# A change to a kernel

A Trainium2 kernel in raw Bass for eight cores. Each change is traced through the code before it is run; then its result is given, and at the end why.

## The inputs

From the reference program:

~~~python
D_MODEL = 1024
BATCH = 1
SEQ = 1024
DEPTH = 1
N_MEM = 256
EPS = 1e-5
Q_BLOCK = 128
NEG = -1e30
DIFF_HEADS = 8
DIFF_HD = 64
DIFF_W = DIFF_HEADS * 2 * DIFF_HD
DIL_GROUPS = ((128, 1), (512, 4), (2048, 16))
DIL_HEADS = 4
DIL_HD = 128
DIL_W = len(DIL_GROUPS) * DIL_HEADS * DIL_HD
DIL_OUT = DIL_HEADS * DIL_HD
X_HEADS = 4
X_HD = D_MODEL // X_HEADS
D_FF = 2816
CONV_W = 3
IN_SIZES = (DIFF_W, DIFF_W, DIFF_W, DIL_W, DIL_W, DIL_W, 2 * D_MODEL)
N_IN = sum(IN_SIZES)
SPLIT_POINTS = tuple(sum(IN_SIZES[:i + 1]) for i in range(len(IN_SIZES) - 1))
kernel_name = "hybrid_diff_dilated_gated_block"
_drawn_inputs = setup_inputs
def setup_inputs(seed: int = 0) -> dict:
    key = jax.random.key(seed)
    ks = jax.random.split(key, 24)
    f32 = jnp.float32
    def w(k, fan_in, fan_out):
        return jax.random.normal(k, (DEPTH, fan_in, fan_out), f32) * fan_in ** -0.5
    def gain(k, shape):
        return 1.0 + 0.02 * jax.random.normal(k, shape, f32)
    return {
        "x": jax.random.normal(ks[0], (BATCH, SEQ, D_MODEL), f32),
        "mem": jax.random.normal(ks[1], (BATCH, N_MEM, D_MODEL), f32),
        "mix_norm_g": gain(ks[2], (DEPTH, D_MODEL)),
        "w_in": w(ks[3], D_MODEL, N_IN),
        "b_gate": 0.02 * jax.random.normal(ks[4], (DEPTH, 2 * D_MODEL), f32),
        "lam_q1": 0.1 * jax.random.normal(ks[5], (DEPTH, DIFF_HD), f32),
        "lam_k1": 0.1 * jax.random.normal(ks[6], (DEPTH, DIFF_HD), f32),
        "lam_q2": 0.1 * jax.random.normal(ks[7], (DEPTH, DIFF_HD), f32),
        "lam_k2": 0.1 * jax.random.normal(ks[8], (DEPTH, DIFF_HD), f32),
        "diff_subln_g": gain(ks[9], (DEPTH, 2 * DIFF_HD)),
        "w_branch_diff": w(ks[10], DIFF_W, D_MODEL),
        "w_branch_dil": w(ks[11], DIL_OUT, D_MODEL),
        "w_out": w(ks[12], D_MODEL, D_MODEL),
        "cross_norm_g": gain(ks[13], (DEPTH, D_MODEL)),
        "mem_norm_g": gain(ks[14], (DEPTH, D_MODEL)),
        "w_cq": w(ks[15], D_MODEL, D_MODEL),
        "w_ckv": w(ks[16], D_MODEL, 2 * D_MODEL),
        "w_co": w(ks[17], D_MODEL, D_MODEL),
        "ffn_norm_g": gain(ks[18], (DEPTH, D_MODEL)),
        "w_up": w(ks[19], D_MODEL, 2 * D_FF),
        "conv_w": jax.random.normal(ks[20], (DEPTH, CONV_W, D_FF), f32) * CONV_W ** -0.5,
        "conv_b": 0.02 * jax.random.normal(ks[21], (DEPTH, D_FF), f32),
        "w_down": w(ks[22], D_FF, D_MODEL),
        "final_norm_g": gain(ks[23], (D_MODEL,)),
    }
def setup_inputs(seed=0):
    import zlib
    import numpy as np
    out = dict(_drawn_inputs(seed))
    spreads = {}
    factors = {'mix_norm_g': 3.422,
     'b_gate': 8.0,
     'lam_q1': 8.0,
     'lam_k2': 3.228,
     'diff_subln_g': 5.628,
     'cross_norm_g': 8.0,
     'mem_norm_g': 8.0,
     'ffn_norm_g': 3.913,
     'conv_b': 5.384,
     'final_norm_g': 2.907}
    for name, (base, spread) in spreads.items():
        noise = np.random.default_rng([zlib.crc32(name.encode()), seed]).standard_normal(out[name].shape)
        drawn = base * np.exp(spread * noise) if base else spread * noise
        out[name] = __import__('jax').numpy.asarray(drawn.astype(out[name].dtype))
    for name, factor in factors.items():
        out[name] = (out[name] * factor).astype(out[name].dtype)
    return out
~~~

## The kernel

This version passes the check below. Parts that the changes do not touch are left out, as marked.

~~~python
import math
from contextlib import ExitStack
import numpy as np
import concourse.bass as bass
from concourse import mybir
ALU = mybir.AluOpType
ACT = mybir.ActivationFunctionType
AX_X = mybir.AxisListType.X
F32 = mybir.dt.float32
F32R = mybir.dt.float32r
CORES = 8
P = 128
D = 1024
S = 1024
MEM = 256
EPS = 1e-5
NK = D // P
HALF = 512
OWN = S // CORES
HALO = 2
Q = HALO + OWN
POS_Q = S - Q
POS_OWN = S - OWN
NB = S // P
DIFF_H = 8
DIL_H = 4
GROUPS = ((128, 1), (512, 4), (2048, 16))
# ... lines 28 to 30 left out
DIFF_SCALE = 64 ** -0.5
# ... lines 32 to 34 left out
DIL_FIRST = [max(0, POS_Q - w) for w, _ in GROUPS]
DIL_N = [S - p for p in DIL_FIRST]
# ... lines 37 to 40 left out
KEPT_KEYS = DIL_H * DIL_KEYS_1
# ... lines 42 to 64 left out
RAW = 5
SPLIT = 4
# ... lines 67 to 100 left out
C_MIX, C_CROSS, C_MEM, C_FFN = (NK * i for i in range(4))
C_GATE = 4 * NK
C_CONVW = C_GATE + 2 * NK
C_CONVB = C_CONVW + 3 * FF_T
C_SUB = C_CONVB + FF_T
# ... lines 106 to 112 stand in the diff
STAGED = 4
MEM_BANKS = 3
BY_ACT = 2
TURN_BLOCK = 32
PARTS = P // TURN_BLOCK
# ... lines 118 to 120 left out
def plan():
    fill, turned, done = {}, {}, {}
    def project(key, tile=None):
        fill[key] = len(fill)
        if tile is not None:
            done[tile] = len(fill)
    def turn(key):
        turned[key] = len(turned)
# ... lines 129 to 147 left out
    for h in range(DIL_H):
        project(("dv", h), dil_tile("v", 0, h))
        turn(("v1", h))
    for key in (("p1", 0), ("p1", 1), ("ph1",), ("pt", 0), ("pt", 1), ("pt", 2), ("ph", 2), ("pt", 3), ("ph", 3)):
        turn(key)
    for h in range(DIL_H):
        turn(("do", h))
    for h in range(DIFF_H):
        project(("k", h, 0))
        project(("q", h), diff_tile("q", h))
        project(("k", h, 1), diff_tile("k", h))
# ... lines 159 to 166 stand in the diff
    for j in range(2 * NK):
        project(("gate", j), W_GATE + j)
        if j == GATES_EARLY - 1:
            diff_turns(turn, DIFF_H - 1)
    for v in range(NK // 2):
        project(("br_dil", v), W_BR_DIL + v)
    for name, first in (("br_diff", W_BR_DIFF), ("out", W_OUT), ("cq", W_CQ), ("co", W_CO)):
        for v in range(NK // 2):
            done[first + 2 * v] = len(fill) + 1
            project((name, v), first + 2 * v + 1)
# ... lines 177 to 196 left out
FILL, TURN, DONE = plan()
def turn_banks():
    bank, before, last = {}, {}, {}
    for key, i in TURN.items():
        bank[key] = 0 if key[0] == "kt" else i % 2
        before[key] = last.get(bank[key])
        last[bank[key]] = key
# ... lines 204 to 206 left out
KEYS_NO = {key: i for i, key in enumerate(key for key in FILL if key[0] == "k")}
# ... lines 208 to 210 left out
def trunk_layer(nc, x, mem, w_stream, columns, ident, lambdas, final_gain, bias_diff, bias_diff_halo, bias_dil, bias_dil_halo, out):
# ... lines 212 to 214 left out
    with ExitStack() as ctx:
        def sb(name, shape, dt=F32, scope=ctx):
            return scope.enter_context(nc.sbuf_tensor(name, shape, dt))
        def sem(name):
            return ctx.enter_context(nc.semaphore(name))
        ps = ctx.enter_context(nc.psum_tensor("ps", [P, 8, HALF], F32))
        SC, TB, STAT = 2, 6, 7
        idn = sb("idn", [P, P])
# ... lines 223 to 225 left out
        small = sb("small", [P, 64])
        dl_small = sb("dl_small", [P, 32])
        o_all = sb("o_all", [P, DIFF_H + DIL_H, Q])
        o_halo = sb("o_halo", [P, DIFF_H, 2 * HALO])
        neglam, sub_gain = small[:, 0:1], small[:, 1:2]
# ... lines 231 to 238 stand in the diff
        mem_rt, x_rt, sub_rt = small[:, 34:36], small[:, 36:44], small[0:Q_TILE, 44:60]
        st_rt = [small[0:Q_TILE, 60:62], small[0:Q_TILE, 62:64]]
        fin_sum, fin_rt = small[:, 26:28], small[:, 6:7]
        def phase(*parts):
            with ExitStack() as scope:
                return [sb(p[0], p[1], p[2] if len(p) > 2 else F32, scope) for p in parts]
        ATTN = 16632
        early = (("attn", [P, ATTN]), ("raw", [P, RAW, NK, P]), ("w_hi", [P, SPLIT, NK, P], F32R),
# ... lines 247 to 254 stand in the diff
        dl_raw = [view(T_RAW[0], 4 * DIL_N[0]).rearrange("p (r n) -> p r n", r=4), view(T_RAW[1], DIL_N[1]), view(T_RAW[2], DIL_N[2])]
        dl_raw_h = view(T_RAW_HALO, DIL_KEYS)
        q_near = view(0, DIL_H * 5 * 32).rearrange("p (h r i) -> p h r i", h=DIL_H, r=5)
        dl_b23 = view(5122, 2 * 256).rearrange("p (g n) -> p g n", g=2)
        dl_u = [view(at, NK * DIL_H * Q).rearrange("p (k h q) -> p k h q", k=NK, h=DIL_H) for at in (0, 10352)]
# ... lines 260 to 270 left out
        dl_ph = view(14976, sum(DIL_HALO))
        dl_bh = view(15496, sum(DIL_HALO))
        dl_pT1 = view(14512, DIL_H * Q).rearrange("p (h q) -> p h q", h=DIL_H)
        dl_pT1b = view(15032, DIL_H * Q).rearrange("p (h q) -> p h q", h=DIL_H)
# ... lines 275 to 283 stand in the diff
        _, mn_f = phase(("gap0", [P, 10 * S]), ("mn_f", [P, NK, MEM]))
        assert 10 * S + 2 * NK * MEM <= ATTN
        sq_x, acc_x = [view(i * S, S) for i in range(2)], view(2 * S, S)
        to_keys = ATTN + RAW * D + 2 * SPLIT * D + 2 * NK * S + NK * Q + S
        _, k_rows = phase(("gap3", [P, to_keys + KEPT_KEYS]), ("k_rows", [P, KEPT_KEYS]))
# ... lines 289 to 314 left out
        const_in, cols_in, idn_in, const_ok, warm = sem("const_in"), sem("cols_in"), sem("idn_in"), sem("const_ok"), sem("warm")
# ... lines 316 to 319 left out
        k_rounded, k_ready, q_rounded = (sem(n) for n in ("k_rounded", "k_ready", "q_rounded"))
# ... lines 321 to 325 left out
        pj_ready, pj_free = sem("pj_ready"), sem("pj_free")
        pair_free = sem("pair_free")
        tb_full, tb_free = sem("tb_full"), sem("tb_free")
        mem_sq, mem_sum, mem_ss, mem_stat, mem_spread = (
            sem("mem_" + n) for n in ("sq", "sum", "ss", "stat", "spread"))
        mem_in = [sem(f"mem_in{i}") for i in range(3)]
        w_first = [sem(f"w_first{i}") for i in range(HALVED)]
        mem_rows, mem_scaled = sem("mem_rows"), sem("mem_scaled")
        mem_out, mem_back = sem("mem_out"), sem("mem_back")
        x_in = [sem(f"x_in{i}") for i in range(NK)]
        x_sq, x_acc, x_ss, x_ms, x_root, x_spread, x_rstd = (
            sem("x_" + n) for n in ("sq", "acc", "ss", "ms", "root", "spread", "rstd"))
        x_hi, x_lo, own_joined, own_normed = sem("x_hi"), sem("x_lo"), sem("own_joined"), sem("own_normed")
        lam_in, lam_dots, lam_exps, lam_ok = sem("lam_in"), sem("lam_dots"), sem("lam_exps"), sem("lam_ok")
        dil_table_in, diff_table_in = sem("dil_table_in"), sem("diff_table_in")
# ... lines 341 to 348 stand in the diff
        xg_ok, sq_ok, sq_added, st_ss, st_ms, st_root, st_spread, st_scaled = (
            sem(n) for n in ("xg_ok", "sq_ok", "sq_added", "st_ss", "st_ms", "st_root", "st_spread", "st_scaled"))
        qpad_ok, xs_max, xs_neg, xs_exp, xs_prob = (sem(n) for n in ("qpad_ok", "xs_max", "xs_neg", "xs_exp", "xs_prob"))
        xh_max, xh_exp, xh_rec, xh_prob = (sem(n) for n in ("xh_max", "xh_exp", "xh_rec", "xh_prob"))
        conv0, conv1, conv2, gelu_ok, m_ok, m_rounded, m_ready = (
            sem(n) for n in ("conv0", "conv1", "conv2", "gelu_ok", "m_ok", "m_rounded", "m_ready"))
        d_rounded, d_ready, down_done = sem("d_rounded"), sem("d_ready"), sem("down_done")
        gain_in, fin_sq, fin_stat, fin_done, fin_out = (
            sem(n) for n in ("gain_in", "fin_sq", "fin_stat", "fin_done", "fin_out"))
# ... lines 358 to 363 left out
        def pj(key, n, rows=P):
            return ps[0:rows, FILL[key] % (MEM_BANKS if key[0] in ("mk", "mv") else 2), 0:n]
# ... lines 366 to 383 left out
        def by_block(ap):
            return ap.rearrange("p (i c r) -> p r c i", c=2, r=4)
# ... lines 386 to 391 left out
        def rounded(i):
            if by_act(i):
                return w_rounded_act, i + 1
# ... lines 395 to 407 stand in the diff
        def _(sp):
            def fill_ring(i):
                kind, n = RING[i]
# ... lines 411 to 447 left out
            def load_tables():
# ... lines 449 to 451 left out
                for h in range(DIL_H):
                    rows = slice(32 * h, 32 * h + 32)
# ... lines 454 to 518 left out
        def _(pool):
            def split(n):
                i = SPLIT_NO[n]
                hi, lo = w_hi[:, i % SPLIT], w_lo[:, i % SPLIT]
                pool.wait_ge(*loaded(n))
                if not by_act(i):
# ... lines 525 to 528 left out
                    pool.tensor_scalar(hi, raw_tile(n), 1.0, 1.0, ALU.mult, ALU.mult).then_inc(w_rounded, 1)
                pool.wait_ge(*rounded(i))
                pool.tensor_tensor(lo, raw_tile(n), hi.bitcast(F32), ALU.subtract).then_inc(w_ready, 1)
            def root(means, mean_ok, value, signal):
                pool.wait_ge(mean_ok, value)
                pool.tensor_tensor(means, means, neg_half[0:means.shape[0], 0:means.shape[-1]],
# ... lines 535 to 546 stand in the diff
                    pool.memset(queries[:, :, 4, :].bitcast(F32), 0.0).then_inc(qpad_zero, 1)
            def dil_tables():
                pool.wait_ge(dil_table_in, 16 * 13)
# ... lines 550 to 605 left out
        def _(pe):
            def wait_bank(key):
                if key[0] in ("mk", "mv"):
                    if FILL[key] >= MEM_BANKS:
                        pe.wait_ge(pj_free, FILL[key] - MEM_BANKS + 1)
                elif key == ("dk", 0):
                    pe.wait_ge(pj_free, FILL[key])
                else:
                    pe.wait_ge(pj_free, FILL[key] - 1)
            def project(key, n, hi, lo, cols, between=()):
                place = SPLIT_NO[n] % SPLIT
                out_ap = pj(key, cols.stop - cols.start)
                if key[-1] == 0:
                    pe.wait_ge(*ready(SPLIT_NO[n]))
                wait_bank(key)
                for k in range(NK):
                    pe.matmul(out_ap, w_hi[:, place, k, :], hi[:, k, cols], start=(k == 0), stop=False)
                    pe.matmul(out_ap, w_hi[:, place, k, :], lo[:, k, cols], start=False, stop=False)
                    last = pe.matmul(out_ap, w_lo[:, place, k, :], hi[:, k, cols], start=False, stop=(k == NK - 1))
# ... lines 625 to 634 stand in the diff
                for k in range(NK):
                    last = pe.matmul(pj(key, Q), raw_tile(n)[:, k, :], h_own[:, k, :], start=(k == 0), stop=(k == NK - 1))
                last.then_inc(pj_ready, 1)
# ... lines 638 to 640 left out
            def turn(key, sources):
                wait_turn(key)
                at = 0
                for source in sources:
                    rows, cols = source.shape
# ... lines 646 to 648 left out
            def token_sums(b, squares, tiles, size):
                for c, first in enumerate(tiles):
                    for k in range(len(squares)):
                        tokens = first if isinstance(first, slice) else slice(first, first + size)
                        last = pe.matmul(ps[0:size, b, c:c + 1], squares[k][:, tokens], ones[:, 0:1],
                                         start=(k == 0), stop=(k == len(squares) - 1))
# ... lines 655 to 661 stand in the diff
                    wait_bank(key)
                if rows.stop == NK:
# ... lines 664 to 776 left out
            def near_scores():
                pe.wait_ge(pj_free, FILL["dq", 0, DIL_H - 1] + 1)
                pe.wait_ge(s_taken, 2)
                keys = [k_rows[:, h * DIL_KEYS_1:(h + 1) * DIL_KEYS_1] for h in range(DIL_H)]
# ... lines 781 to 802 left out
            def weigh(r):
                halo = 8 if r >= 2 else 0
# ... lines 805 to 817 left out
            def dil_out(h):
# ... lines 819 to 821 left out
                out_ap = bank(tb(key), Q)
# ... lines 823 to 832 left out
            def diff_steps(h):
                def difference(i):
                    pe.wait_ge(df_comb, h + 1)
                    turn(("a", h, i), [df_a[:, j * P:(j + 1) * P] for j in range(4 * i, 4 * i + 4)])
                return [lambda i=i: difference(i) for i in range(2)]
            def diff_out(h):
# ... lines 839 to 845 stand in the diff
                last.then_inc(tb_full, 1)
            pe.wait_ge(x_lo, NK)
# ... lines 848 to 888 left out
            project_own(("q", 0), diff_tile("q", 0))
            for h in range(DIL_H):
# ... lines 891 to 907 stand in the diff
                    wait_bank(key)
# ... lines 909 to 925 stand in the diff
                        for m in range(2):
                            rows = slice(64 * m, 64 * m + 64)
                            last = pe.matmul(bank(SC + 2 * m + i), q[rows, HALO:Q], k[rows, i * HALF:(i + 1) * HALF],
# ... lines 929 to 947 stand in the diff
                                             ones[:, 0:1], start=True, stop=True)
                    last.then_inc(sub_ss, 1)
                if j == GATES_EARLY + 6:
# ... lines 951 to 956 left out
            def wait_pair(key):
                if key[0] == "b" and key[1] < UP_RING:
                    pe.wait_ge(pair_free, max(i for i in range(N_PAIRS) if (i + SC) % PAIRS == key[1]) + 1)
# ... lines 960 to 1041 left out
            for kind, f in ff_order():
# ... lines 1043 to 1049 left out
                if kind == "down":
# ... lines 1051 to 1057 left out
                    for i in range(2):
# ... lines 1059 to 1061 left out
                        last = pe.matmul(bank(4 + i), m_lo[:, f % 3, :], d_hi[:, place, cols], start=False, stop=(f == FF_T - 1),
                                         skip_group_check=True)
# ... lines 1064 to 1068 left out
        def _(dve):
            def take(key, out_ap, rstd_row):
                dve.wait_ge(pj_ready, FILL[key] + 1)
                dve.tensor_tensor(out_ap, pj(key, rstd_row.shape[-1]), rstd_row, ALU.mult).then_inc(pj_free, 1)
# ... lines 1073 to 1087 stand in the diff
                if k == 0:
                    dve.tensor_copy(acc_x, sq_x[0]).then_inc(x_acc, 1)
                else:
                    dve.wait_ge(x_acc, k)
                    dve.tensor_tensor(acc_x, acc_x, sq_x[k % 2], ALU.add).then_inc(x_acc, 1)
            def low_x(k):
                dve.wait_ge(x_hi, k + 1)
                dve.wait_ge(x_sq, k + 1)
                hi, lo = (rows.rearrange("p (r c i) -> p r c i", r=4, c=2) for rows in (h_hi[:, k, :].bitcast(F32), h_lo[:, k, :]))
# ... lines 1097 to 1148 left out
            def take_query(g, h):
                key, queries = ("dq", g, h), dl_q[:, g - 1, h, :]
# ... lines 1151 to 1153 left out
                dve.tensor_scalar(queries[:, 0:HALO], pj(key, HALO), DIL_SCALE, None, ALU.mult).then_inc(pj_free, 1)
# ... lines 1155 to 1162 left out
            dve.tensor_scalar(sub_gain, col[:, C_SUB:C_SUB + 1], 1.0 - LAM_INIT, None, ALU.mult).then_inc(lam_ok, 1)
            dve.wait_ge(lam_exps, 1)
            dve.scalar_tensor_tensor(neglam, lam_exp[:, 1:2], -LAM_INIT, lam_exp[:, 0:1], ALU.add,
                                     ALU.subtract).then_inc(lam_ok, 1)
# ... lines 1167 to 1172 stand in the diff
                    heads = slice(64 * half, 64 * half + 64)
                    rows = pj(key, 2 * Q).rearrange("p (h q) -> p h q", h=2)
                    lo, hi = qp_lo[:, n % 2, :, heads], qp_hi[:, n % 2, :, heads].bitcast(F32)
# ... lines 1176 to 1179 left out
                    dve.tensor_tensor(lo[:, 4].rearrange("p (h i) -> p h i", h=2)[:, :, 0:HALO], rows[:, :, 0:HALO],
                                      hi[:, 4].rearrange("p (h i) -> p h i", h=2)[:, :, 0:HALO], ALU.subtract).then_inc(pj_free, 1)
# ... lines 1182 to 1232 left out
            def take_near_values(h):
# ... lines 1234 to 1237 left out
                rows = pj(key, DIL_KEYS_1).rearrange("p (b i) -> p b i", b=NB)
# ... lines 1239 to 1266 left out
            def take_weighed(r):
                halo = 8 if r >= 2 else 0
                for q in range(4):
# ... lines 1270 to 1274 left out
                    for c in range(2):
                        for j in range(2):
                            at = c * (192 + halo) + 32 * j
                            out_ap = dl_u[1][:, k, :, HALO:Q].rearrange("p k h (i s r) -> p r s k h i", s=4, r=4)[:, r, c + 2 * j]
# ... lines 1279 to 1284 left out
                    out_ap = dl_u[0][:, k, :, HALO:Q].rearrange("p k h (i r) -> p r k h i", r=4)[:, r]
                    dve.tensor_tensor(out_ap, sums[:, :, 64:192].rearrange("p k (h i) -> p k h i", h=DIL_H),
                                      gain.unsqueeze(3).to_broadcast([P, 2, DIL_H, 32]), ALU.mult).then_inc(u_free, 1)
            def take_values(h, i):
                key, b = ("v", h, i), slice(4 * (h % 2) + 2 * i, 4 * (h % 2) + 2 * i + 2)
# ... lines 1290 to 1302 stand in the diff
                        dve.wait_ge(diff_table, 2 * h)
                        dve.tensor_scalar(df_bias, df_bias, 0.5, None, ALU.mult).then_inc(diff_table, 1)
                        dve.tensor_scalar(df_bias_h, df_bias_h, 0.5, None, ALU.mult).then_inc(diff_table, 1)
                        return
                    dve.wait_ge(diff_table_in, 32)
# ... lines 1308 to 1370 stand in the diff
                                      ALU.add).then_inc(sub_halo, 1)
                if j == GATES_EARLY + 4:
                    mean(sub_rt, ps[0:Q_TILE, 5, 0:2 * DIFF_H], P, sub_ss, 1, sub_ms)
                if j == GATES_EARLY + 7:
# ... lines 1375 to 1379 left out
            def take_two(key, out_ap, other, op):
                dve.wait_ge(pj_ready, FILL[key] + 1)
                dve.tensor_tensor(out_ap, two(key), other, op).then_inc(pair_free, 1)
# ... lines 1383 to 1394 left out
            def add_squares(i):
                dve.wait_ge(sq_ok, (i + 1) * NK // 2)
                dve.tensor_reduce(sq_sum[:, :], sq[:, :, :].rearrange("p k q -> p q k"), AX_X, ALU.add).then_inc(sq_added, 1)
# ... lines 1398 to 1402 left out
            dve.tensor_scalar(rstd[:, 0, :], bank(TB, Q), X_SCALE, None, ALU.mult).then_inc(st_scaled, 1)
            dve.wait_ge(st_scaled, 1)
            def query(v):
# ... lines 1406 to 1412 stand in the diff
                scores = ps[:, pair_bank(key), 0:2 * MEM].rearrange("p (h m) -> p h m", h=2)
                heads = slice(2 * g, 2 * g + 2)
                dve.wait_ge(pj_ready, FILL[key] + 1)
                dve.tensor_reduce(x_mx[:, heads], scores, AX_X, ALU.max).then_inc(xs_max, 1)
                dve.wait_ge(xs_max, g + 1)
                dve.tensor_scalar(x_nm[:, heads], x_mx[:, heads], -1.0, None, ALU.mult).then_inc(xs_neg, 1)
            def cross_norm(g):
                heads = slice(2 * g, 2 * g + 2)
                dve.wait_ge(xs_exp, 2 * g + 2)
                dve.reciprocal(x_rd[:, heads], x_den[:, heads]).then_inc(pair_free, 1)
# ... lines 1423 to 1431 left out
            halo_scores = ps[:, pair_bank(key), 0:MEM]
# ... lines 1433 to 1485 left out
        def _(act):
# ... lines 1487 to 1587 left out
            def take_far(r):
# ... lines 1589 to 1594 left out
                for c in range(2):
# ... lines 1596 to 1599 left out
                    last = act.activation(dl_pT[r % 2][:, c, at:at + 64].rearrange("p (s h i) -> p s h i", s=2, h=DIL_H), far, ACT.Copy,
                                          scale=scale)
                last.then_inc(tb_free, 1)
            def take_far_halo(r):
# ... lines 1604 to 1606 left out
                for b, (c, at) in enumerate(((0, 192), (1, 192), (1, 196))):
                    last = act.activation(dl_pT[r % 2][:, c, at:at + DIL_H], blocks[:, b, :, r - 2], ACT.Copy,
                                          scale=x_rt[:, 2 * r + c:2 * r + c + 1])
# ... lines 1610 to 1619 left out
            def diff_copies(h):
                copies = []
                for i in range(2):
                    copies.append(lambda key=("a", h, i), i=i:
                                  turn_out(key, df_aT[:, 4 * i:4 * i + 4, 0:OWN], blocks_of(key, 4)))
                return copies
# ... lines 1626 to 1649 left out
            act.activation(dl_ph, dl_ph, ACT.Exp, bias=dl_m[:, 4:5], accum_out=dl_den[:, 4:5]).then_inc(dl_exp, 1)
# ... lines 1651 to 1659 left out
            take_far_halo(2)
            take_far(3)
# ... lines 1662 to 1676 stand in the diff
                        dil_out(s)
                keys_over(copies, [(("k", h, 1), slice(HALF, S))])
                if h == 0:
                    for s in range(2, DIL_H):
# ... lines 1681 to 1695 stand in the diff
            act.activation(sq[:, :, :], o_all[:, 0:DIFF_H, :], ACT.Square).then_inc(sub_sq, 1)
            act.wait_ge(pj_free, FILL["gate", 2 * NK - 1] + 1)
            for at in (NK, 0):
                act.activation(gates[:, at:at + NK, :], gates[:, at:at + NK, :], ACT.Sigmoid).then_inc(gate_ok, 1)
            def feed(name, v, c_gain):
                act.wait_ge(pair_free, pair_no((name, v)) + 1)
                for k in (2 * v, 2 * v + 1):
                    act.activation(xg[:, k, :], x_own[:, k, :], ACT.Copy,
                                   scale=col[:, c_gain + k:c_gain + k + 1]).then_inc(xg_ok, 1)
# ... lines 1705 to 1745 left out
            for f in range(FF_T):
# ... lines 1747 to 1751 left out
                act.activation(cv[:, f % 3, :], ab[:, f % 3, 0, 0:OWN], ACT.Identity,
                               scale=col[:, C_CONVW + f:C_CONVW + f + 1],
                               bias=col[:, C_CONVB + f:C_CONVB + f + 1]).then_inc(conv0, 1)
# ... lines 1755 to 1786 left out
        keys = first + np.arange(n)
# ... lines 1788 to 1790 left out
    own, halo = POS_OWN + np.arange(OWN), POS_Q + np.arange(HALO)
# ... lines 1792 to 1794 left out
    dil, rows = [np.concatenate([table(q, DIL_FIRST[g], DIL_N[g], *GROUPS[g]) for g in range(3)], axis=1) for q in (own, halo)]
# ... lines 1796 to 1808 left out
    comb = np.zeros((P, 2), np.float32)
# ... lines 1810 to 1824 left out
    for core in range(CORES):
# ... lines 1826 to 1839 left out
~~~

## The check

Each version is built for the chip and then run in the instruction-level simulator with its race detector on. The run must end, and the outputs must be finite and agree with the reference within bounds. A version can fail by a data race, a semaphore race, a deadlock, NaN or inf, wrong values, a read of memory that it has not written, or a refusal by the build. The simulator fills memory that was never written with NaN and refuses most reads of bytes that still belong to an earlier tile. The race detector takes semaphore waits and drains, with what follows from them, as order. Queue order serves between TensorE's matmuls and transposes, except in the row-tile case below; on another engine it does not order a compute instruction's write after an earlier compute instruction's read, whatever the distance. It also counts as data races, when nothing orders them, two engines on one PSUM bank and 32-partition quadrant, reads included; two matmuls from different row tiles of one tiling mode into one bank and quadrant; and two Pool instructions in which different Q7 cores both read or both write the same 16 partitions, the cores being counted from each operand's start partition. A wait on an engine's compute instruction covers its earlier compute instructions. Most reads of SBUF or PSUM bytes last written under another tensor's name are refused, padding included.

## Change 1, to the kernel above

~~~diff
--- before.py
+++ after.py
@@ -106,7 +106,8 @@
 C_MASK = C_SUB + 1
 C_COMB = C_MASK + Q
 C_ALL = C_COMB + 2
-GATES_EARLY = 4
+GATES_EARLY = 5
+HALO_GATE = 1
 X_STEP = (2, 3, 4, 5, 6, 7, 9, 10)
 X_AT = {n: k for k, n in enumerate(X_STEP)}
 HALVED = 3
@@ -159,8 +160,6 @@
         if h:
             diff_turns(turn, h - 1)
         project(("v", h, 0))
-        project(("h", h, 0))
-        project(("h", h, 1))
         project(("v", h, 1))
         if h % 2:
             done[diff_tile("v", h - 1)] = done[diff_tile("v", h)] = len(fill)
@@ -231,8 +230,10 @@
         lam_dot, lam_exp = small[:, 2:4], small[:, 4:6]
         mx, nm, den, rd = (small[:, 8 + 2 * i:10 + 2 * i] for i in range(4))
         coef = small[:, 16:17]
-        mxh, nmh, denh, rdh = small[:, 17:21], small[:, 21:22], small[:, 22:23], small[:, 23:24]
-        mh, sign = small[:, 24:25], small[:, 25:26]
+        mxh, nmh, denh, rdh = (small[:, at:at + 1] for at in (17, 21, 22, 23))
+        own_stats = small[:, 21:23]
+        neg_all, den_all, own_weight = (small[:, at:at + 1] for at in (18, 19, 20))
+        sign = small[:, 25:26]
         slope = dl_small[:, 0:1]
         dl_mx, dl_m = dl_small[:, 1:11], dl_small[:, 11:16]
         dl_den, dl_rd = dl_small[:, 16:21], dl_small[:, 21:26]
@@ -247,8 +248,10 @@
                  ("w_lo", [P, SPLIT, NK, P], F32R), ("h_hi", [P, NK, S], F32R), ("h_lo", [P, NK, S], F32R),
                  ("h_own", [P, NK, Q]), ("rstd_x", [P, S]), ("k_hi", [P, KEPT_KEYS], F32R), ("k_lo", [P, KEPT_KEYS], F32R),
                  ("q_hi", [P, Q], F32R), ("q_lo", [P, Q], F32R),
-                 ("qh_hi", [P, P], F32R), ("qh_lo", [P, P], F32R))
-        attn, raw, w_hi, w_lo, h_hi, h_lo, h_own, rstd_x, k_hi, k_lo, q_hi, q_lo, qh_hi, qh_lo = phase(*early)
+                 ("qh", [P, TURN_BLOCK]), ("sel", [P, P]), ("part_stats", [P, 28]))
+        attn, raw, w_hi, w_lo, h_hi, h_lo, h_own, rstd_x, k_hi, k_lo, q_hi, q_lo, qh, sel, part_stats = phase(*early)
+        part_mask, sign_mask, part_weights, part_scratch = (part_stats[:, at:at + PARTS] for at in (0, 4, 8, 12))
+        shared_in = part_stats[:, 16:24]
         def view(at, n):
             return attn[:, at:at + n]
         T_RAW, T_RAW_HALO = (0, 1032, 1674), 2700
@@ -275,9 +278,10 @@
         dl_pT = [view(at, 2 * 264).rearrange("p (c n) -> p c n", c=2) for at in (16080, 15552)]
         dl_pT1c = view(16608, DIL_H * HALO).rearrange("p (h q) -> p h q", h=DIL_H)
         _, wk = phase(("gap7", [P, ATTN + RAW * D]), ("wk", [P, 2, DIL_H, NK, P]))
-        df_raw, df_raw_h, df_bias, df_bias_h = (view(at, S) for at in (6 * S, 7 * S, 8 * S, 6 * S))
+        df_raw, df_raw_h, df_bias = (view(at, S) for at in (6 * S, 7 * S, 8 * S))
         df_p = [view(at, S) for at in (2048, 3072)]
-        df_a, df_ph = view(10 * S, S), view(11 * S, S)
+        df_a = view(10 * S, S)
+        df_ph, df_bias_h = (view(at, S // PARTS) for at in (11 * S, 6 * S))
         df_v = view(0, 2 * S).rearrange("p (b e) -> p b e", e=2 * P)
         AT = OWN + 2 * HALO
         df_aT = view(12 * S, NB * (OWN + TURN_BLOCK)).rearrange("p (b q) -> p b q", q=OWN + TURN_BLOCK)
@@ -341,8 +345,8 @@
         dil_table, diff_table = sem("dil_table"), sem("diff_table")
         dl_s, dl_sum, dl_max, dl_neg, dl_exp, dl_rec, dl_prob, dl_zero = (
             sem("dl_" + n) for n in ("s", "sum", "max", "neg", "exp", "rec", "prob", "zero"))
-        df_s, df_max, df_hmax, df_neg, df_exp, df_rec, df_coef, df_scaled, df_comb, df_halo, df_turned = (
-            sem("df_" + n) for n in ("s", "max", "hmax", "neg", "exp", "rec", "coef", "scaled", "comb", "halo", "turned"))
+        df_s, df_max, df_hstat, df_neg, df_exp, df_rec, df_coef, df_scaled, df_comb, df_halo, df_turned = (
+            sem("df_" + n) for n in ("s", "max", "hstat", "neg", "exp", "rec", "coef", "scaled", "comb", "halo", "turned"))
         gate_ok, sub_halo, sub_sq, sub_ss, sub_ms, sub_root, sub_spread, sub_ok = (
             sem(n) for n in ("gate_ok", "sub_halo", "sub_sq", "sub_ss", "sub_ms", "sub_root", "sub_spread", "sub_ok"))
         y_ok, own_in = sem("y_ok"), sem("own_in")
@@ -395,13 +399,10 @@
             return w_rounded, sum(not by_act(j) for j in range(i + 1))
         def ready(i):
             return w_ready, i + 1
-        def by_part(queries):
-            return queries[:, :].rearrange("p (i c) -> p i c", i=PARTS)
+        halo_bank, shared_stats = ps[:, SC + 3, 0:S // PARTS], ps[:, SC + 2, 0:2 * PARTS]
         def halo_place(m):
             rows = slice(64 * m, 64 * m + 64)
-            return rows, (rows, slice(None), slice(HALO * m, HALO * m + HALO))
-        def halo_of(key, rows):
-            return ps[rows, FILL[key] % 2, 0:HALO].unsqueeze(1).to_broadcast([rows.stop - rows.start, PARTS, HALO])
+            return rows, (rows, slice(HALO * m, HALO * m + HALO))
         def over(ap, n):
             return ap.unsqueeze(1).to_broadcast([P, n, ap.shape[-1]])
         @block.sync
@@ -535,12 +536,11 @@
                                    ALU.pow).then_inc(signal, 1)
             pool.memset(ones[:, :], 1.0).then_inc(const_ok, 1)
             pool.memset(neg_half[:, :], -0.5).then_inc(const_ok, 1)
-            pool.memset(qh_hi[:, :].bitcast(F32), 0.0).then_inc(const_ok, 1)
-            pool.memset(qh_lo[:, :].bitcast(F32), 0.0).then_inc(const_ok, 1)
+            pool.memset(qh[:, :], 0.0).then_inc(const_ok, 1)
             for h in range(DIL_H):
-                pool.wait_ge(const_ok, 4 + h)
+                pool.wait_ge(const_ok, 3 + h)
                 pool.memset(dl_small[32 * h:32 * h + 32, 0:1], 4.0 ** -(h + 1)).then_inc(const_ok, 1)
-            pool.wait_ge(const_ok, 4 + DIL_H)
+            pool.wait_ge(const_ok, 3 + DIL_H)
             def clear_queries():
                 pool.wait_ge(pj_ready, FILL["mv", NK // 2 - 1, 1] + 1)
                 for queries in (qp_hi, qp_lo):
@@ -625,10 +625,6 @@
                     if between and 1 <= k <= STEPS:
                         between.pop(0)()
                 last.then_inc(pj_ready, 1)
-            def products3(out_ap, hi, lo, keys_at):
-                pe.matmul(out_ap, hi, k_hi[keys_at], start=True, stop=False)
-                pe.matmul(out_ap, hi, k_lo[keys_at], start=False, stop=False)
-                return pe.matmul(out_ap, lo, k_hi[keys_at], start=False, stop=True)
             def project_own(key, n):
                 pe.wait_ge(*loaded(n))
                 wait_bank(key)
@@ -655,7 +651,7 @@
                 return last
             def spread(b, column, first, size):
                 return pe.transpose(ps[:, b, first:first + size], column.to_broadcast([size, P]), idn[0:size, 0:size])
-            pe.wait_ge(const_ok, 4 + DIL_H)
+            pe.wait_ge(const_ok, 3 + DIL_H)
             def mem_keys(n, rows):
                 key = ("mk", n)
                 if rows.start == 0:
@@ -839,7 +835,7 @@
                 key = ("o", h)
                 pe.wait_ge(tb_free, TURN[key])
                 pe.wait_ge(pj_free, FILL["v", h // 2 * 2 + 1, 1] + 1)
-                pe.wait_ge(df_turned, PARTS * (h + 1))
+                pe.wait_ge(df_turned, h + 1)
                 head = slice(h % 2 * P, (h % 2 + 1) * P)
                 for j in range(NB):
                     last = pe.matmul(bank(tb(key), AT), df_v[:, j, head], df_aT[:, j, 0:AT], start=(j == 0), stop=(j == NB - 1))
@@ -891,17 +887,21 @@
                 dil_out(h)
                 if h == 1:
                     project(("k", 0, 1), diff_tile("k", 0), h_hi, h_lo, slice(HALF, S))
+            def share_halo(h):
+                pe.wait_ge(df_hstat, h + 1)
+                pe.matmul(shared_stats, sel[:, :], shared_in, start=True, stop=True).then_inc(df_s, 1)
             for h in range(DIFF_H):
                 if h:
                     steps = diff_steps(h - 1)
                     project(("k", h, 0), diff_tile("k", h), h_hi, h_lo, slice(0, HALF),
                             [] if h % 2 else [lambda: None, lambda: None, lambda: diff_out(h - 2)])
+                    share_halo(h - 1)
                     project_own(("q", h), diff_tile("q", h))
                     project(("k", h, 1), diff_tile("k", h), h_hi, h_lo, slice(HALF, S), steps)
                     assert not steps
                     if h % 2 == 0:
                         diff_out(h - 1)
-                def pair_values(i):
+                def pair_values(i, between=None):
                     key, n = ("v", h, i), diff_tile("v", h // 2 * 2)
                     for j in range(0 if h % 2 or i else 2):
                         pe.wait_ge(*ready(SPLIT_NO[n + j]))
@@ -909,17 +909,23 @@
                     for j in range(2):
                         b = 4 * (h % 2) + 2 * i + j
                         last = values_by_token(ps[:, FILL[key] % 2, 2 * P * j:2 * P * (j + 1)], h_hi, h_lo, slice(b * P, (b + 1) * P), n)
+                        if between is not None and j == 0:
+                            between()
                     last.then_inc(pj_ready, 1)
-                pair_values(0)
-                if h:
-                    pe.wait_ge(df_max, 2 * h)
-                def halo_scores(i):
-                    key = ("h", h, i)
-                    wait_bank(key)
-                    products3(pj(key, HALF), qh_hi[:, :], qh_lo[:, :],
-                              (slice(None), slice(i * HALF, (i + 1) * HALF))).then_inc(pj_ready, 1)
+                def halo_scores():
+                    pe.wait_ge(pj_free, FILL["k", h, 1] + 1)
+                    if h:
+                        pe.wait_ge(df_max, 3 * h)
+                    keys = k_rows[:, 0:S].rearrange("p (b i) -> p b i", b=NB)
+                    for i in range(PARTS):
+                        part = slice(i * TURN_BLOCK, (i + 1) * TURN_BLOCK)
+                        last = pe.matmul(halo_bank[part], qh[:, :], keys[:, :, part], start=True, stop=True, skip_group_check=True)
+                    last.then_inc(df_s, 1)
+                pair_values(0, halo_scores)
                 pe.wait_ge(pj_free, FILL["q", h] + 1)
                 for i in range(2):
+                    if i:
+                        pe.wait_ge(df_max, 3 * h + 1)
                     pe.wait_ge(k_ready, KEYS_NO["k", h, i] + 1)
                     passes = [(q, k) for q, k in ((q_hi, k_hi), (q_hi, k_lo), (q_lo, k_hi))]
                     for n_pass, (q, k) in enumerate(passes):
@@ -929,19 +935,19 @@
                                              start=(n_pass == 0), stop=(n_pass == 2))
                             if i and n_pass == 2:
                                 last.then_inc(df_s, 1)
-                    halo_scores(i)
                 pair_values(1)
             steps = [lambda: diff_out(DIFF_H - 2)] + diff_steps(DIFF_H - 1)
             for j in range(2 * NK):
                 project_own(("gate", j), W_GATE + j)
-                if j < GATES_EARLY:
-                    if steps:
-                        steps.pop(0)()
+                if steps:
+                    steps.pop(0)()
+                if j == HALO_GATE:
+                    share_halo(DIFF_H - 1)
                 if j == GATES_EARLY - 1:
                     diff_out(DIFF_H - 1)
                 if j == GATES_EARLY + 3:
                     pe.wait_ge(sub_sq, 1)
-                    pe.wait_ge(df_max, 2 * DIFF_H)
+                    pe.wait_ge(df_max, 3 * DIFF_H)
                     for h in range(DIFF_H):
                         for t, first in enumerate(Q_TILES):
                             last = pe.matmul(ps[0:Q_TILE, 5, 2 * h + t:2 * h + t + 1], sq[:, h, first:first + Q_TILE],
@@ -1073,15 +1079,14 @@
             def mean(out_ap, sums, count, sums_ok, value, signal):
                 dve.wait_ge(sums_ok, value)
                 dve.tensor_scalar(out_ap, sums, 1.0 / count, EPS, ALU.mult, ALU.add).then_inc(signal, 1)
-            def take_keys(keys):
-                def low(key, at):
-                    dve.wait_ge(k_rounded, KEYS_NO[key] + 1)
-                    dve.tensor_tensor(k_lo[:, at], k_rows[:, at], k_hi[:, at].bitcast(F32), ALU.subtract).then_inc(k_ready, 1)
-                for i, (key, at, tokens) in enumerate(keys):
-                    take(key, k_rows[:, at], rstd_x[:, tokens])
-                    if i:
-                        low(*keys[i - 1][0:2])
-                low(*keys[-1][0:2])
+            def take_keys(h, i):
+                at = slice(i * HALF, (i + 1) * HALF)
+                take(("k", h, i), k_rows[:, at], rstd_x[:, at])
+            def low_keys(h, i):
+                at = slice(i * HALF, (i + 1) * HALF)
+                dve.wait_ge(df_s, 4 * h + 1)
+                dve.wait_ge(k_rounded, KEYS_NO["k", h, i] + 1)
+                dve.tensor_tensor(k_lo[:, at], k_rows[:, at], k_hi[:, at].bitcast(F32), ALU.subtract).then_inc(k_ready, 1)
             dve.wait_ge(const_in, 16)
             def add_square(k):
                 dve.wait_ge(x_sq, k + 1)
@@ -1167,6 +1172,13 @@
             dve.wait_ge(lam_ok, 2)
             dve.scalar_tensor_tensor(sign, col[:, C_COMB + 1:C_COMB + 2], neglam, col[:, C_COMB:C_COMB + 1],
                                      ALU.mult, ALU.add).then_inc(lam_ok, 1)
+            dve.wait_ge(idn_in, 16)
+            by_row = idn[:, :].rearrange("p (j i) -> p j i", j=PARTS)
+            dve.tensor_reduce(part_mask, by_row, AX_X, ALU.add).then_inc(lam_ok, 1)
+            dve.tensor_reduce(sel[:, 0:TURN_BLOCK], idn[:, :].rearrange("p (j i) -> p i j", j=PARTS), AX_X, ALU.add).then_inc(lam_ok, 1)
+            dve.wait_ge(lam_ok, 5)
+            dve.tensor_scalar(sign_mask, part_mask, sign, None, ALU.mult)
+            dve.tensor_copy(sel[:, TURN_BLOCK:].rearrange("p (j i) -> p j i", i=TURN_BLOCK), over(sel[:, 0:TURN_BLOCK], PARTS - 1))
             def low_absorbed(n):
                 for half in range(2):
                     key = ("qp", n, half)
@@ -1290,13 +1302,22 @@
                 dve.wait_ge(pj_ready, FILL[key] + 1)
                 dve.tensor_tensor(df_v[:, b, :], pj(key, HALF).rearrange("p (b e) -> p b e", b=2),
                                   x_rt[:, b].unsqueeze(2).to_broadcast([P, 2, 2 * P]), ALU.mult).then_inc(pj_free, 1)
+            def finish_halo(h):
+                dve.wait_ge(df_s, 4 * h + 4)
+                dve.tensor_reduce(neg_all, shared_stats[:, 0:PARTS], AX_X, ALU.min).then_inc(df_neg, 1)
+                dve.wait_ge(df_exp, 4 * h + 4)
+                dve.tensor_tensor_reduce(part_scratch, part_weights, sign_mask, 1.0, 0.0, ALU.mult, ALU.add, own_weight)
+                dve.tensor_tensor_reduce(part_stats[:, 24:28], part_weights, shared_stats[:, PARTS:2 * PARTS], 1.0, 0.0, ALU.mult, ALU.add,
+                                         den_all).then_inc(df_coef, 1)
+                dve.wait_ge(df_coef, 2 * h + 2)
+                dve.reciprocal(rdh, den_all).then_inc(df_rec, 1)
+                dve.wait_ge(df_rec, 2 * h + 2)
+                dve.tensor_scalar(df_ph, df_ph, rdh, own_weight, ALU.mult, ALU.mult).then_inc(df_halo, 1)
             def turn_halo(h):
                 dve.wait_ge(df_halo, h + 1)
                 if h:
                     dve.wait_ge(tb_full, TURN["o", h - 1] + 1)
-                for i in range(PARTS):
-                    part = slice(i * TURN_BLOCK, (i + 1) * TURN_BLOCK)
-                    dve.transpose(df_aT[part, :, OWN:], df_ph[part].rearrange("p (b q) -> p b q", b=NB)[:, :, part]).then_inc(df_turned, 1)
+                dve.transpose(df_aT[:, :, OWN:], df_ph.rearrange("p (b q) -> p b q", b=NB)).then_inc(df_turned, 1)
             for h in range(DIFF_H):
                 def next_slope():
                     if h:
@@ -1308,63 +1329,56 @@
                     dve.tensor_scalar(df_bias.rearrange("p (r c i) -> p r c i", r=4, c=2), by_block(df_raw), 0.5, None,
                                       ALU.mult).then_inc(diff_table, 1)
                     dve.wait_ge(diff_table, 1)
-                    dve.tensor_scalar(df_bias_h.rearrange("p (r c i) -> p r c i", r=4, c=2), by_block(df_raw_h), 0.5, None,
-                                      ALU.mult).then_inc(diff_table, 1)
-                take_keys([(("k", h, 0), slice(0, HALF), slice(0, HALF))])
+                    for i in range(PARTS):
+                        part = slice(i * TURN_BLOCK, (i + 1) * TURN_BLOCK)
+                        last = dve.tensor_scalar(df_bias_h[part].rearrange("p (r c i) -> p r c i", r=4, c=2),
+                                                 by_block(df_raw_h[part, i * S // PARTS:(i + 1) * S // PARTS]), 0.5, None, ALU.mult)
+                    last.then_inc(diff_table, 1)
+                take_keys(h, 0)
                 if h:
+                    finish_halo(h - 1)
                     turn_halo(h - 1)
                 if h == 0:
                     for r in range(4):
                         take_weighed(r)
                 key = ("q", h)
                 dve.wait_ge(q_rounded, h + 1)
-                for m in range(2):
-                    rows, at = halo_place(m)
-                    dve.scalar_tensor_tensor(by_part(qh_lo)[at], halo_of(key, rows), DIFF_SCALE, by_part(qh_hi)[at].bitcast(F32),
-                                             ALU.mult, ALU.subtract)
                 dve.scalar_tensor_tensor(q_lo[:, :], pj(key, Q), DIFF_SCALE, q_hi[:, :].bitcast(F32), ALU.mult,
                                          ALU.subtract).then_inc(pj_free, 1)
-                take_keys([(("k", h, 1), slice(HALF, S), slice(HALF, S))])
+                take_keys(h, 1)
                 next_slope()
+                for i in range(2):
+                    low_keys(h, i)
+                dve.wait_ge(diff_table, 2 * h + 2)
+                dve.tensor_tensor_reduce(df_ph, halo_bank, df_bias_h, 1.0, -3e38, ALU.add, ALU.max, mxh).then_inc(df_max, 1)
                 take_values(h, 0)
-                dve.wait_ge(diff_table, 2 * h + 2)
-                def halo_max(i):
-                    key = ("h", h, i)
-                    at = slice(i * HALF, (i + 1) * HALF)
-                    dve.wait_ge(pj_ready, FILL[key] + 1)
-                    dve.tensor_tensor_reduce(df_ph[:, at], pj(key, HALF), df_bias_h[:, at], 1.0, -3e38, ALU.add, ALU.max,
-                                             mxh[:, i:i + 1]).then_inc(pj_free, 1)
-                halo_max(0)
                 for m in range(2):
-                    dve.wait_ge(df_s, 2 * h + m + 1)
+                    dve.wait_ge(df_s, 4 * h + m + 2)
                     dve.tensor_tensor_reduce(df_p[m], banks(SC + 2 * m, S), df_bias, 1.0, -3e38, ALU.add, ALU.max,
                                              mx[:, m:m + 1]).then_inc(df_max, 1)
-                dve.wait_ge(df_max, 2 * h + 2)
+                dve.wait_ge(df_max, 3 * h + 3)
                 dve.tensor_scalar(nm, mx, -1.0, None, ALU.mult).then_inc(df_neg, 1)
-                halo_max(1)
-                dve.wait_ge(pj_free, FILL["h", h, 1] + 1)
-                dve.tensor_reduce(mh, mxh[:, 0:2], AX_X, ALU.max).then_inc(df_hmax, 1)
-                dve.wait_ge(df_hmax, h + 1)
-                dve.tensor_scalar(nmh, mh, -1.0, None, ALU.mult).then_inc(df_neg, 1)
-                dve.wait_ge(df_exp, 3 * h + 2)
+                dve.tensor_scalar(nmh, mxh, -1.0, None, ALU.mult).then_inc(df_neg, 1)
+                dve.wait_ge(df_exp, 4 * h + 2)
                 dve.reciprocal(rd, den).then_inc(df_rec, 1)
                 dve.wait_ge(df_rec, 2 * h + 1)
                 dve.tensor_scalar(coef, rd[:, 1:2], neglam, None, ALU.mult).then_inc(df_coef, 1)
                 dve.tensor_scalar(df_p[0], df_p[0], rd[:, 0:1], None, ALU.mult).then_inc(df_scaled, 1)
-                dve.wait_ge(df_coef, h + 1)
+                dve.wait_ge(df_coef, 2 * h + 1)
                 dve.wait_ge(df_scaled, h + 1)
                 dve.scalar_tensor_tensor(df_a, df_p[1], coef, df_p[0], ALU.mult, ALU.add).then_inc(df_comb, 1)
-                dve.wait_ge(df_exp, 3 * h + 3)
-                dve.reciprocal(rdh, denh).then_inc(df_rec, 1)
+                dve.wait_ge(df_exp, 4 * h + 3)
+                dve.tensor_tensor(shared_in.rearrange("p (s j) -> p s j", j=PARTS), own_stats.unsqueeze(2).to_broadcast([P, 2, PARTS]),
+                                  over(part_mask, 2), ALU.mult).then_inc(df_hstat, 1)
                 take_values(h, 1)
-                dve.wait_ge(df_rec, 2 * h + 2)
-                dve.tensor_scalar(df_ph, df_ph, rdh, sign, ALU.mult, ALU.mult).then_inc(df_halo, 1)
-            turn_halo(DIFF_H - 1)
             for j in range(2 * NK):
                 key = ("gate", j)
                 dve.wait_ge(pj_ready, FILL[key] + 1)
                 dve.tensor_scalar(gates[:, j, :], pj(key, Q), col[:, C_GATE + j:C_GATE + j + 1], None,
                                   ALU.add).then_inc(pj_free, 1)
+                if j == HALO_GATE:
+                    finish_halo(DIFF_H - 1)
+                    turn_halo(DIFF_H - 1)
                 if j == GATES_EARLY:
                     dve.wait_ge(tb_free, TURN["o", DIFF_H - 1] + 1)
                     dve.tensor_tensor(o_all[:, 0:DIFF_H, 0:HALO], o_halo[:, :, 0:HALO], o_halo[:, :, HALO:2 * HALO],
@@ -1406,7 +1420,7 @@
                 key = ("cq", v)
                 take_two(key, qx[:, 2 * v:2 * v + 2, :], over(rstd[:, 0, :], 2), ALU.mult)
                 dve.wait_ge(pair_free, pair_no(key) + 1)
-                dve.wait_ge(const_ok, 5 + DIL_H)
+                dve.wait_ge(const_ok, 4 + DIL_H)
                 dve.tensor_copy(qpad[:, 2 * v:2 * v + 2, 0:HALO], qx[:, 2 * v:2 * v + 2, 0:HALO]).then_inc(qpad_ok, 1)
             def cross_max(g):
                 key = ("xs", g)
@@ -1662,15 +1676,19 @@
             take_far_halo(3)
             act.dma_start(df_raw, bias_diff).then_inc(diff_table_in, 16)
             act.dma_start(df_raw_h, bias_diff_halo).then_inc(diff_table_in, 16)
+            def halo_weights(h):
+                act.wait_ge(df_neg, 3 * h + 3)
+                act.activation(part_weights, shared_stats[:, 0:PARTS], ACT.Exp, scale=-1.0, bias=neg_all).then_inc(df_exp, 1)
             for h in range(DIFF_H):
                 copies = diff_copies(h - 1) if h else []
                 if h:
                     keys_over([] if h % 2 else [lambda: diff_out(h - 2)], [(("k", h, 0), slice(0, HALF))])
+                    halo_weights(h - 1)
                 key = ("q", h)
                 act.wait_ge(pj_ready, FILL[key] + 1)
                 for m in range(2):
                     rows, at = halo_place(m)
-                    act.activation(by_part(qh_hi)[at], halo_of(key, rows), ACT.Copy, scale=DIFF_SCALE)
+                    act.activation(qh[at], ps[rows, FILL[key] % 2, 0:HALO], ACT.Copy, scale=DIFF_SCALE)
                 act.activation(q_hi[:, :], pj(key, Q), ACT.Copy, scale=DIFF_SCALE).then_inc(q_rounded, 1)
                 if h == 0:
                     for s in range(2):
@@ -1681,15 +1699,17 @@
                         dil_out(s)
                 elif h % 2 == 0:
                     diff_out(h - 1)
-                act.wait_ge(df_neg, 2 * h + 1)
+                act.wait_ge(df_neg, 3 * h + 1)
                 for m in range(2):
                     act.activation(df_p[m], df_p[m], ACT.Exp, bias=nm[:, m:m + 1],
                                    accum_out=den[:, m:m + 1]).then_inc(df_exp, 1)
-                act.wait_ge(df_neg, 2 * h + 2)
+                act.wait_ge(df_neg, 3 * h + 2)
                 act.activation(df_ph, df_ph, ACT.Exp, bias=nmh, accum_out=denh).then_inc(df_exp, 1)
             diff_out(DIFF_H - 2)
-            for copy in diff_copies(DIFF_H - 1):
-                copy()
+            copy_first, copy_second = diff_copies(DIFF_H - 1)
+            copy_first()
+            halo_weights(DIFF_H - 1)
+            copy_second()
             diff_out(DIFF_H - 1)
             act.wait_ge(sub_halo, 1)
             act.wait_ge(tb_free, TURN["o", DIFF_H - 1] + 1)
~~~

### Trace

1. Hunks in order.
- GATES_EARLY goes 4 to 5; HALO_GATE = 1. plan() drops two "h" fills per head.
- `small`: mxh 17, neg_all 18, den_all 19, own_weight 20, nmh 21, denh 22, rdh 23; own_stats is 21:23.
- qh_hi/qh_lo (256 words) become qh 32 + sel 128 + part_stats 28 = 188 words.
- df_ph and df_bias_h shrink to 256 columns. df_hmax becomes df_hstat.
- halo_bank is bank 5, columns 0:256; shared_stats is bank 4, columns 0:8.
- const_ok loses one memset, so its counts fall by one.
- PE: halo_scores, share_halo, moved waits. DVE: masks, split take/low, finish_halo, one transpose. ACT: halo_weights, qh copies.

2. Fill order. Per head the plan has k0, q, k1, v0, v1. DVE frees in the same order: take_keys(h,0), q_lo, take_keys(h,1), take_values(h,0), take_values(h,1). Two fills per head vanish, so bank parity is kept. The v tiles' `done` comes after v1 as before.

3. df_s: halo_scores gives 4h+1, the i=1 passes give 4h+2 and 4h+3, and share_halo(h) in the next head gives 4h+4. DVE waits 4h+1, 4h+m+2 and 4h+4. For h=7 share_halo comes at gate 1, giving 32. df_max is 3 per head: halo, m0, m1; waits are 3h, 3h+1, 3h+3 and 24 at the end. df_neg: nm 3h+1, nmh 3h+2, neg_all 3h+3. df_exp: 4h+1 and 4h+2, halo 4h+3, weights 4h+4. df_coef: 2h+1, 2h+2. df_rec the same. All agree, and each semaphore's printed increments come from one engine.

4. const_ok: ones 1, neg_half 2, qh 3, the loop to 7; PE waits 3+4 = 7. The later wait becomes 4+4 = 8, matching the old 9 less one. lam_ok: 1, 2, sign 3, part_mask 4, sel 5; the wait for 5 covers sign and sel[:,0:32].

5. Are k_rows and k_lo the same bytes? gap3 is to_keys + KEPT_KEYS, and to_keys ends where k_hi starts, so k_rows lies on k_lo. halo_scores reads k_rows 0:1024, which must all be last written under that name. take_keys(h,0) and take_keys(h,1) write both halves, and PE waits `pj_free, FILL["k", h, 1] + 1`. low_keys overwrites only after `df_s, 4h+1` and k_rounded. The next take_keys waits for pj_ready of a later PE group, and matmuls end in order. Closed.

6. halo_scores geometry. qh is [128,32], moving keys[:, :, part] is 8 x 32 = 256 columns, output is partitions 32i to 32i+32 of bank 5. Column starts 0/32/64/96 are legal. `start=True` clears bits per bank and quadrant (the Trainium skill, PSUM), so the parts do not clear one another. Rows 4 to 31 see zeros from the memset, so they are finite. Operands are all fp32.

7. Bias. Token t = 8i + 4c + r sits at column 256r + 128c + i. Part 2 takes i = 64..95, tokens 512..767, and df_raw_h[part, 512:768] is exactly that range, reordered (r c i) with i=32. df_bias_h lies over df_raw (6*S); `diff_table, 1` comes first. The four instructions have one SBUF input each, so the two-input hang does not arise.

8. Do PSUM banks clash? Scores use 2+2m+i. Bank 5 is written by the scores only at i=1, after df_max 3h+1. Bank 4 is written by share_halo(h-1) after df_hstat, past the DVE reads of head h-1. Its readers are neg_all (DVE), then ACT after df_neg, then DVE after df_exp: never two at once. PE's next write to bank 4 follows pj_free of k1, which DVE raises after finish_halo(h-1), itself after ACT's df_exp. At h=0, q_rounded and pj_free cover earlier ACT and DVE uses. Closed.

9. Maths. part_mask[p,j] is 1 when p//32 = j; sel[q,p] is 1 when q%32 = p%32. The matmul gives every row the four nm and four den values of its residue. neg_all = min(nm) = -max; weights = exp(-nm_j + neg_all) = exp(max_j - max). den_all is the weighted sum, own_weight the own weight times sign. A fully masked part has nm near 1e30 times the head's slope and a weight of 0, while its den is 256; no NaN. All parts masked: the difference is 0 and weights are 1. The largest part has weight 1, so den_all is at least about 1.

10. Transpose. Block b, partition 32i+a, column q gets df_ph[32i+q, b, a], the key 32i+a of block b. That is the layout df_v wants; AT uses columns 0..3 of the 32.

11. Is the write of df_ph at head h ordered after the transpose read of head h-1 on DVE, where queue order does not serve? low_keys waits df_s 4h+1, whose PE instruction waited pj_free of take_keys(h,1), issued by DVE after turn_halo(h-1). Covered. At h=0, df_ph (11264..11519) lies in dl_u[1] (10352..14511); the same wait follows all PE dil_out calls.

12. Small operands. own_weight is written without an increment, but df_coef 2h+2 is on the following instruction and covers it; df_halo is waited before its next write. shared_in is rewritten after df_s 4h. nmh is reread and rewritten behind df_hstat, then df_s. part_weights is rewritten by ACT after df_neg 3h+3, past DVE's reads. sign_mask is read after df_s 4, which follows df_hstat. qh is rewritten after pj_ready of q, past halo_scores(h-1); its reader is reached through q_rounded and pj_free. Each closes.

13. Deadlock in mid heads. h=2: PE k0 with diff_out(0) (df_turned 1, from DVE h=1), share_halo(1), q, k1, diff_out(1). DVE: take k0, finish_halo(1) (needs share and ACT weights), turn_halo(1) waits o,0, which is inside k0. ACT: keys k0, then weights, then q. No cycle. The i=1 wait for df_max 3h+1 needs low_keys, which needs k_rounded and df_s 4h+1, both earlier. At h=0 ACT rounds k1 before dil_out(2), and take_keys(0,1) no longer waits for anything new.

14. Tail. j=0: diff_out(6); j=1: difference 0 and share_halo(7); j=2: difference 1; j=4: diff_out(7), df_turned 8. DVE after gate 1 runs finish_halo(7); ACT runs copy_first before the weights, fed at j=1. Gate 3 needs gate 1 free, gate 4 needs gate 2, and neither is held by a later PE instruction. sub_sq at j=8 follows DVE j=5. Gates 0 and 1 are now written before finish_halo(7); where `gates` lies is left out, so an overlap with df_ph, sel or part_stats cannot be settled.

15. Nothing traced fails. The riskiest new access is halo_scores' read of k_rows over k_lo's bytes, closed by `dve.wait_ge(df_s, 4 * h + 1)`. Left open are the placement of `gates` and whether the builder takes a [128,8,32] moving operand against a [32,256] output; the element counts agree. The forecast is a pass.

Verdict before the run: it passes the check (chance of passing: 82 in 100).

### Result

The version passed the check. It also gave the right result on a Trainium2 chip.

## Why change 1 passed

A near version failed with a data race:

~~~text
RaceCondition: Single-core race (core 0)
READ(k_rows) without proper synchronization with prior op WRITE(k_lo) which is DVE instruction #304, but this READ is only synchronized with DVE instructions through #303.
Prior Instruction I-5566 : DVE TensorTensor wait:S[k_rounded]>=2 out=[dt.float32r@k_lo_set+512:[[1088, 128], [1, 512]]] in=[dt.float32@k_rows_set+512:[[1088, 128], [1, 512]], dt.float32@k_hi_set+512:[[1088, 128], [1, 512]]] op=AluOpType.subtract  update:S[k_ready]++1
[cut]
~~~

From that version to this one (the hunks that bear on the fault; 9 others are left out):

~~~diff
--- before.py
+++ after.py
@@ -908,5 +902,5 @@
                     if h % 2 == 0:
                         diff_out(h - 1)
-                def pair_values(i):
+                def pair_values(i, between=None):
                     key, n = ("v", h, i), diff_tile("v", h // 2 * 2)
                     for j in range(0 if h % 2 or i else 2):
@@ -916,20 +910,21 @@
                         b = 4 * (h % 2) + 2 * i + j
                         last = values_by_token(ps[:, FILL[key] % 2, 2 * P * j:2 * P * (j + 1)], h_hi, h_lo, slice(b * P, (b + 1) * P), n)
+                        if between is not None and j == 0:
+                            between()
                     last.then_inc(pj_ready, 1)
-                pair_values(0)
-                if h:
-                    pe.wait_ge(df_max, 2 * h)
                 def halo_scores():
-                    key = ("h", h)
-                    wait_bank(key)
                     pe.wait_ge(pj_free, FILL["k", h, 1] + 1)
+                    if h:
+                        pe.wait_ge(df_max, 3 * h)
                     keys = k_rows[:, 0:S].rearrange("p (b i) -> p b i", b=NB)
                     for i in range(PARTS):
                         part = slice(i * TURN_BLOCK, (i + 1) * TURN_BLOCK)
-                        last = pe.matmul(ps[part, FILL[key] % 2, 0:S // PARTS], qh[:, :], keys[:, :, part], start=True, stop=True,
-                                         skip_group_check=True)
-                    last.then_inc(pj_ready, 1)
+                        last = pe.matmul(halo_bank[part], qh[:, :], keys[:, :, part], start=True, stop=True, skip_group_check=True)
+                    last.then_inc(df_s, 1)
+                pair_values(0, halo_scores)
                 pe.wait_ge(pj_free, FILL["q", h] + 1)
                 for i in range(2):
+                    if i:
+                        pe.wait_ge(df_max, 3 * h + 1)
                     pe.wait_ge(k_ready, KEYS_NO["k", h, i] + 1)
                     passes = [(q, k) for q, k in ((q_hi, k_hi), (q_hi, k_lo), (q_lo, k_hi))]
@@ -941,6 +936,4 @@
                             if i and n_pass == 2:
                                 last.then_inc(df_s, 1)
-                    if i == 0:
-                        halo_scores()
                 pair_values(1)
             steps = [lambda: diff_out(DIFF_H - 2)] + diff_steps(DIFF_H - 1)
@@ -1087,13 +1080,12 @@
                 dve.wait_ge(sums_ok, value)
                 dve.tensor_scalar(out_ap, sums, 1.0 / count, EPS, ALU.mult, ALU.add).then_inc(signal, 1)
-            def take_keys(keys):
-                def low(key, at):
-                    dve.wait_ge(k_rounded, KEYS_NO[key] + 1)
-                    dve.tensor_tensor(k_lo[:, at], k_rows[:, at], k_hi[:, at].bitcast(F32), ALU.subtract).then_inc(k_ready, 1)
-                for i, (key, at, tokens) in enumerate(keys):
-                    take(key, k_rows[:, at], rstd_x[:, tokens])
-                    if i:
-                        low(*keys[i - 1][0:2])
-                low(*keys[-1][0:2])
+            def take_keys(h, i):
+                at = slice(i * HALF, (i + 1) * HALF)
+                take(("k", h, i), k_rows[:, at], rstd_x[:, at])
+            def low_keys(h, i):
+                at = slice(i * HALF, (i + 1) * HALF)
+                dve.wait_ge(df_s, 4 * h + 1)
+                dve.wait_ge(k_rounded, KEYS_NO["k", h, i] + 1)
+                dve.tensor_tensor(k_lo[:, at], k_rows[:, at], k_hi[:, at].bitcast(F32), ALU.subtract).then_inc(k_ready, 1)
             dve.wait_ge(const_in, 16)
             def add_square(k):
@@ -1345,5 +1335,5 @@
                                                  by_block(df_raw_h[part, i * S // PARTS:(i + 1) * S // PARTS]), 0.5, None, ALU.mult)
                     last.then_inc(diff_table, 1)
-                take_keys([(("k", h, 0), slice(0, HALF), slice(0, HALF))])
+                take_keys(h, 0)
                 if h:
                     finish_halo(h - 1)
@@ -1356,18 +1346,17 @@
                 dve.scalar_tensor_tensor(q_lo[:, :], pj(key, Q), DIFF_SCALE, q_hi[:, :].bitcast(F32), ALU.mult,
                                          ALU.subtract).then_inc(pj_free, 1)
-                take_keys([(("k", h, 1), slice(HALF, S), slice(HALF, S))])
+                take_keys(h, 1)
                 next_slope()
+                for i in range(2):
+                    low_keys(h, i)
+                dve.wait_ge(diff_table, 2 * h + 2)
+                dve.tensor_tensor_reduce(df_ph, halo_bank, df_bias_h, 1.0, -3e38, ALU.add, ALU.max, mxh).then_inc(df_max, 1)
                 take_values(h, 0)
-                dve.wait_ge(diff_table, 2 * h + 2)
-                key = ("h", h)
-                dve.wait_ge(pj_ready, FILL[key] + 1)
-                dve.tensor_tensor_reduce(df_ph, pj(key, S // PARTS), df_bias_h, 1.0, -3e38, ALU.add, ALU.max, mxh).then_inc(pj_free, 1)
                 for m in range(2):
-                    dve.wait_ge(df_s, 2 * h + m + 1)
+                    dve.wait_ge(df_s, 4 * h + m + 2)
                     dve.tensor_tensor_reduce(df_p[m], banks(SC + 2 * m, S), df_bias, 1.0, -3e38, ALU.add, ALU.max,
                                              mx[:, m:m + 1]).then_inc(df_max, 1)
-                dve.wait_ge(df_max, 2 * h + 2)
+                dve.wait_ge(df_max, 3 * h + 3)
                 dve.tensor_scalar(nm, mx, -1.0, None, ALU.mult).then_inc(df_neg, 1)
-                dve.wait_ge(pj_free, FILL[key] + 1)
                 dve.tensor_scalar(nmh, mxh, -1.0, None, ALU.mult).then_inc(df_neg, 1)
                 dve.wait_ge(df_exp, 4 * h + 2)
~~~

The riskiest access is `keys = k_rows[:, 0:S]` in `halo_scores`. By the `phase` layout, `k_rows` lies on the bytes of `k_lo`, so every `low_keys` write destroys what the halo matmuls read. `halo_scores` first waits `pj_free, FILL["k", h, 1] + 1`, so both halves are written under the name `k_rows`. DVE then holds both subtractions at `dve.wait_ge(df_s, 4 * h + 1)`, the count on the last halo matmul.

The near version called `halo_scores()` inside the score loop after pass `i == 0`. Its `take_keys` wrote `k_lo` behind `k_rounded` alone. DVE #304 is such a write: `k_lo_set+512` with `S[k_rounded]>=2`, the second half of head 0. The PE read was synchronized only through #303, likely the take of that half, which `pj_free` covers. Its first half was already overwritten, since PE had waited for `k_ready`.

This version puts the halo matmuls between the two value groups of `pair_values(0, halo_scores)`, before any `k_ready` wait, and delays both subtractions. The next head's `take_keys` waits for a later PE group. The deciding rule is the message's and the check's: the read and the write need a semaphore order. The byte overlap comes from the code. Moving the scores to bank 5 is safe beside the other scores there because PE waits `df_max, 3 * h` before the halo matmuls, from head 1 on, and `df_max, 3 * h + 1` before the second-half scores.

The trace in hindsight. The forecast was right. Step 5 decided it: it found that `k_rows` and `k_lo` share bytes and named both closing waits, and step 15 named the same access as the riskiest. Recounted: `df_s` 4 per head, `df_max` 3, `df_neg` 3, `df_exp` 4, `const_ok` 7 then 8, and `dl_u[1]` 10352 to 14511 all hold. Step 9's "nm near 1e30" and "its den is 256" rested on table lines left out. Step 14 left `gates` open and step 15 the [128,8,32] operand against [32,256]; the result settles both, for simulator and chip.

To carry over. When a matmul is changed to read a buffer that shares bytes with a later result, check that every later write under the other name is ordered after that matmul, for example by a wait for its own count or for that of a later PE matmul, and that all the halves it reads are written before it.
